# A change to a kernel

A Trainium2 kernel in raw Bass. Each change is traced through the code before it is run; then its result is given, and at the end why.

## The inputs

From the reference program:

~~~python
D_MODEL = 1024
BATCH = 1
SEQ = 256
DEPTH = 2
D_MIX = D_MODEL
N_MIXERS = 4
GROUP_W = D_MIX // N_MIXERS
MLA_HEADS = 4
MLA_V = GROUP_W // MLA_HEADS
MLA_NOPE = MLA_V
MLA_ROPE = MLA_NOPE // 2
MLA_Q_RANK = D_MODEL // 4
MLA_KV_RANK = D_MODEL // 8
ROPE_THETA = 10000.0
MAX_START = 4096
CONV_CH = GROUP_W
CONV_K = 3
GMLP_GROUPS = 4
GMLP_CHUNK = 128
NSA_HEADS = 4
NSA_DH = GROUP_W // NSA_HEADS
CMP_LEN = 32
CMP_STRIDE = 16
CMP_HIDDEN = 4 * NSA_DH
SEL_LEN = 64
N_SELECT = 16
WINDOW = 512
Q_BLOCK = 128
FORCE_SCORE = 1e4
D_FF = 7 * D_MODEL // 2
N_EXPERTS = 8
TOP_K = 2
EPS = 1e-6
NEG = -1e30
IN_SIZES = (MLA_Q_RANK, MLA_KV_RANK, MLA_ROPE,
            CONV_CH, CONV_CH, CONV_CH,
            GROUP_W, GROUP_W,
            NSA_HEADS * NSA_DH,
            NSA_DH, NSA_DH, NSA_DH, NSA_DH, NSA_DH, NSA_DH,
            NSA_HEADS * 3)
D_IN = sum(IN_SIZES)
kernel_name = 'hybrid_mla_conv_gmlp_nsa_moe'
~~~

The reference program's inputs, by name, type and shape:

~~~text
x: float32 [1, 256, 1024]
positions: int32 [1, 256]
attn_norm: float32 [2, 1024]
w_in: float32 [2, 1024, 2348]
mla_q_norm: float32 [2, 256]
mla_w_uq: float32 [2, 256, 384]
mla_kv_norm: float32 [2, 128]
mla_w_ukv: float32 [2, 128, 512]
conv_w: float32 [2, 3, 256]
gmlp_ln: float32 [2, 256]
gmlp_w_s: float32 [2, 4, 128, 128]
gmlp_b_s: float32 [2, 4, 128]
nsa_pe_k: float32 [2, 32, 64]
nsa_w1_k: float32 [2, 2048, 256]
nsa_w2_k: float32 [2, 256, 64]
nsa_pe_v: float32 [2, 32, 64]
nsa_w1_v: float32 [2, 2048, 256]
nsa_w2_v: float32 [2, 256, 64]
group_norm: float32 [2, 4, 256]
w_o: float32 [2, 1024, 1024]
ffn_norm: float32 [2, 1024]
dense_w_gate: float32 [1, 1024, 3584]
dense_w_up: float32 [1, 1024, 3584]
dense_w_down: float32 [1, 3584, 1024]
moe_router: float32 [1, 1024, 8]
moe_w_gate: float32 [1, 8, 1024, 3584]
moe_w_up: float32 [1, 8, 1024, 3584]
moe_w_down: float32 [1, 8, 3584, 1024]
final_norm: float32 [1024]
~~~

## The kernel

This version passes the check below. Parts that the changes do not touch are left out, as marked.

~~~python
from contextlib import ExitStack
import concourse.bass as bass
from concourse import mybir
ALU = mybir.AluOpType
ACT = mybir.ActivationFunctionType
F32 = mybir.dt.float32
F32R = mybir.dt.float32r
I32 = mybir.dt.int32
AX_X = mybir.AxisListType.X
P = 128
EPS = 1e-6
NEG = -1e30
HUGE = 3.0e38
NOPE, ROPE, HEADS = 64, 32, 4
# ... lines 15 to 22 left out
W = 512
RING = 3
PARTS = 3
def hybrid_trunk(nc, x, positions, rope_inv, attn_norm, w_in, mla_q_norm, mla_w_uq, mla_kv_norm, mla_w_ukv,
# ... lines 27 to 29 left out
    _, SEQ, D = x.shape
    L = attn_norm.shape[0]
    NB = SEQ // P
# ... lines 33 to 36 left out
    E = moe_w_gate.shape[1]
# ... lines 38 to 50 left out
    ORDER = [(0, 0, 0), (0, 0, 1), (1, 0, 0), (1, 0, 1)]
# ... lines 52 to 54 left out
    PIECES = len(ORDER)
# ... lines 56 to 62 left out
    SLOTS, FEW = P, P // 2
# ... lines 64 to 68 left out
    MAX_OVER = 2 * SEQ // (SLOTS + 1)
# ... lines 70 to 76 left out
    STEP_CHUNK = [MOE_CHUNKS[c] for _, c in STEPS]
# ... lines 78 to 111 left out
    with ExitStack() as ctx:
# ... lines 113 to 116 left out
        bank = [ctx.enter_context(nc.psum_tensor(f"bank{i}", [P, W], F32)) for i in range(8)]
# ... lines 118 to 162 left out
        junk = tsb("junk", [P, D])
# ... lines 164 to 181 left out
        xs = sb("xs", [P, NB, D])
# ... lines 183 to 212 left out
        fin_row = sb("fin_row", [P, D])
# ... lines 214 to 233 left out
        ms = sb("ms", [P, 16])
        rs = sb("rs", [P, 16])
# ... lines 236 to 244 left out
        rsg = sb("rsg", [P, 3, NB, E])
        cnt = sb("cnt", [P, 2])
# ... lines 247 to 256 left out
        cap = sb("cap", [P, E])
# ... lines 258 to 262 left out
        over_i = sb("over_i", [P, 1 + MAX_OVER], I32)
# ... lines 264 to 268 left out
        ggT = sb("ggT", [P, NB, P])
# ... lines 270 to 279 left out
        ye = y[:, 0, :]
# ... lines 281 to 303 left out
        s_achain = sem("scalar_chain")
        s_pchain = sem("pool_chain")
        s_ms = sem("mean_square_ready")
# ... lines 307 to 332 left out
        s_h = sem("residual_ready")
# ... lines 334 to 374 left out
        s_y = sem("groups_done")
# ... lines 376 to 385 left out
        s_over = sem("crowded_experts_known")
        s_rk = sem("ranks_in_psum")
        s_gm = sem("slot_matrices_ready")
        s_col = sem("expert_columns")
# ... lines 390 to 395 left out
        s_yadd = sem("expert_add_done")
        s_ysa = sem("expert_added")
        s_out = sem("output_stored")
# ... lines 399 to 407 left out
        m_ggp = sem("moe_gates_turned")
        m_ggT = sem("moe_gates_ready")
        m_ye = sem("moe_out_ready")
        m_ysp = sem("moe_scattered")
        m_add = sem("moe_added")
# ... lines 413 to 448 left out
        def split_schedule(split, silu, product, turned_out):
            for j in range(PIECES + 1):
# ... lines 451 to 458 left out
                if j < PIECES:
# ... lines 460 to 488 left out
                assert STEP_OF[NARROW_AT[NARROW_AT.index(e) - 1], MC - 1] <= m
        assert not any(STEP_NARROW[m] and STEP_NARROW[m + 1] for m in range(M - 1))
        def gather_bank(e, r):
            return bank[6 + r if e == 0 else 7 if e == 1 else 1 + 2 * r]
        SILU_AT = {last_piece(0, m): m for m in range(M)}
# ... lines 494 to 499 stand in the diff
            row_loads.append((vrows[row_at[name]:row_at[name] + n, :], src))
        def small(dst, src):
            small_loads.append((dst, src))
        row("attn", L * KT, attn_norm.rearrange("l (k p) -> (l k) p", p=P))
        row("ffn", L * KT, ffn_norm.rearrange("l (k p) -> (l k) p", p=P))
        row("q", L * QR // P, mla_q_norm.rearrange("l (k p) -> (l k) p", p=P))
        row("kv", L * KVR // P, mla_kv_norm.rearrange("l (k p) -> (l k) p", p=P))
        row("group", L * KT, group_norm.rearrange("l g (k p) -> (l g k) p", p=P))
        row("bs", L * 4, gmlp_b_s.rearrange("l g p -> (l g) p"))
        row("pe_k", L * 16, nsa_pe_k.rearrange("l (a b) d -> (l a) (b d)", b=2))
        row("pe_v", L * 16, nsa_pe_v.rearrange("l (a b) d -> (l a) (b d)", b=2))
        for b in range(NB):
            small(pos_i[:, b:b + 1], positions[0, b * P:(b + 1) * P].rearrange("(p o) -> p o", o=1))
        small(inv[:, :], rope_inv.to_broadcast([P, HALF]))
        small(ws_raw[:, :, :], gmlp_w_s.rearrange("l g i j -> i (l g) j"))
        for l in range(L):
            small(ln_row[:, l, :], gmlp_ln[l:l + 1, :].to_broadcast([P, GW]))
            small(cw_row[:, l, :], conv_w[l:l + 1].rearrange("l k c -> l (k c)").to_broadcast([P, 3 * GW]))
# ... lines 518 to 522 left out
        small(fin_row[:, :], final_norm.rearrange("(o n) -> o n", o=1).to_broadcast([P, D]))
# ... lines 524 to 532 left out
        def _(sp):
            def reader(q):
                l, j = divmod(q, MIX)
# ... lines 536 to 540 left out
            def load(q, dst, src):
                l, j = divmod(q, MIX)
                if j >= RING:
                    sp.wait_ge(*reader(q - RING))
                elif l:
                    sp.wait_ge(s_hi, PIECES - 2 * RING + 2 * (j + 1))
                    sp.wait_ge(s_lo, PIECES - 2 * RING + 2 * (j + 1))
                sp.dma_start(dst, src).then_inc(loaded[q % RING], 16)
            def tiled(q):
                return wtile[q % RING].rearrange("p (k n) -> p k n", k=KT)
            def load_mixer(l):
                q = chunk_mix[l]
                for j, (c, n) in enumerate(IN_CHUNKS):
                    if l == 0 and j == 1:
                        sp.wait_ge(s_rows, 16 * len(row_loads))
                    if l == 0 and j == RING:
                        for dst, src in small_loads:
                            sp.dma_start(dst, src).then_inc(s_small, 16)
                    src = w_in[l, :, c:c + n].rearrange("(k p) n -> p k n", p=P)
                    if q == 0:
                        sp.dma_start(half_chunk(0, 0, n), src[:, 0:KT // 2, :]).then_inc(s_first, 16)
                        sp.dma_start(half_chunk(0, 1, n), src[:, KT // 2:, :]).then_inc(loaded[0], 16)
# ... lines 563 to 572 left out
            def load_ffn(f, l, wg, wu, wd, g=0):
                for j, (part, n, hh) in enumerate(ORDER):
                    if j < 2 * RING:
                        sp.wait_ge(*reader(MIX * (l + 1) - RING + j // 2))
                    if j < 2 * RING and not isinstance(f, int):
                        sp.wait_ge(s_used, f * PIECES)
# ... lines 579 to 586 left out
                    sp.dma_start(piece_in[j % (2 * RING)].rearrange("p (k n) -> p k n", k=k),
                                 src.rearrange("(k p) n -> p k n", p=P)).then_inc(landed[j % (2 * RING)], 16)
            def load_experts():
                expert = [0] * E
                for j, (part, m, i) in enumerate(MOE_ORDER):
                    a, (c, n) = STEPS[m][0], STEP_CHUNK[m]
                    if a and (part, m, i) == (0, STEP_OF[a, 0], 0):
                        if a == 1:
                            sp.wait_ge(m_ord, 1)
                        expert[a] = sp.value_load(order_i[0:1, a:a + 1], min_val=0, max_val=E - 1)
                    if j >= MOE_SLOTS:
                        sp.wait_ge(s_used, PIECES + j - MOE_SLOTS + 1)
                    elif j < 2:
                        sp.wait_ge(*reader(MIX * L - RING))
                    elif j < 5:
                        sp.wait_ge(s_y, 2 * L - 1)
                    elif j < 5 + PARTS:
                        sp.wait_ge(s_y, 2 * L)
                    else:
                        sp.wait_ge(*reader(MIX * L - RING + (j - 3 - PARTS) // 2))
# ... lines 607 to 614 left out
                    sp.dma_start(MOE_IN[j % MOE_SLOTS].rearrange("p (k n) -> p k n", k=k),
                                 src.rearrange("(k p) n -> p k n", p=P)).then_inc(MOE_LANDED[j % MOE_SLOTS], 16)
            def load_moe(e, f, g):
                load_ffn(f, L - 1, *(w[0, bass.ds(e, 1), :, :].rearrange("o k n -> (o k) n")
                                     for w in (moe_w_gate, moe_w_up, moe_w_down)), g)
            for b in range(NB):
                sp.dma_start(h[:, b, :], x[0, b * P:(b + 1) * P, :]).then_inc(s_x[b], 16)
            sp.wait_ge(s_vz, 1)
            for dst, src in row_loads[1::2]:
                sp.dma_start(dst, src).then_inc(s_rows, 16)
            load_mixer(0)
            load_ffn(0, 0, dense_w_gate[0], dense_w_up[0], dense_w_down[0])
            load_mixer(1)
            load_experts()
            sp.wait_ge(s_over, 1)
            n_over = sp.value_load(over_i[0:1, 0:1], min_val=0, max_val=MAX_OVER)
            with sp.Fori(0, MAX_OVER) as i:
# ... lines 632 to 641 stand in the diff
            def link(ins):
                pc_n[0] += 1
                ins.then_inc(s_pchain, 1)
                pool.wait_ge(s_pchain, pc_n[0])
            pool.memset(vrows[:, :], 0.0).then_inc(s_vz, 1)
            for t, v in ((ident, 0.0), (amask, 0.0), (tri, 1.0), (ones, 1.0), (neghalf, -0.5), (hidR, 0.0),
                         (vcd, 0.0), (pc, 0.0), (shift, 0.0), (carry, 0.0), (cmask, 0.0), (cvalid, 1.0),
                         (cnt, 0.0)):
# ... lines 650 to 656 left out
            pool.sem_inc(s_ident, 1)
# ... lines 658 to 673 left out
            for r, a in enumerate(RANK_AT):
# ... lines 675 to 677 left out
            def root(src, dst, n, signal):
                link(pool.tensor_scalar(src, src, EPS, None, ALU.add))
                pool.tensor_tensor(dst, src, neghalf[:, 0:n], ALU.pow).then_inc(signal, 1)
            for l in range(L):
                pool.wait_ge(s_ms, l + 1)
                root(ms[:, 0:NB], rs[:, 0:NB], NB, s_rs)
                pool.wait_ge(s_cms, l + 1)
                root(ms[:, 2:2 + 2 * NB], rs[:, 2:2 + 2 * NB], 2 * NB, s_crs)
                if l == 0:
                    pool.wait_ge(s_wsc, 1)
                    pool.affine_select(out=wsT[:, :, :], in_=wsT[:, :, :], compare_op=ALU.is_ge, fill=0.0,
                                       base=0, pattern=[[0, L * 4], [1, P]],
                                       channel_multiplier=-1).then_inc(s_ws, 1)
                pool.wait_ge(s_mv, l + 1)
                root(mv[:, :, 1], rs[:, 6:6 + NB], NB, s_grs)
                pool.wait_ge(s_gms, 2 * l + 1)
                root(ms[:, 8:8 + 3 * NB], rs[:, 8:8 + 3 * NB], 3 * NB, s_gsc)
                pool.wait_ge(s_gms, 2 * l + 2)
                root(ms[:, 8 + 3 * NB:8 + 4 * NB], rs[:, 8 + 3 * NB:8 + 4 * NB], NB, s_gsc)
                for b in range(NB):
                    pool.wait_ge(s_hms, NB * l + b + 1)
                    root(ms[:, b:b + 1], rs[:, b:b + 1], 1, s_hrs)
            for e in range(E - 1):
                pool.wait_ge(m_ye, e + 1)
                if NARROW[e]:
                    for side in range(2):
                        pool.dma_start(parked[rows_before(e):rows_before(e + 1), side * W:(side + 1) * W],
                                       ye[side * FEW:(side + 1) * FEW, 0:W]).then_inc(m_park, 16)
                else:
                    pool.dma_start(parked[rows_before(e):rows_before(e + 1), :], ye).then_inc(m_park, 16)
            pool.wait_ge(m_park, 16 * parks_before(E - 1))
            pool.wait_ge(m_row, 1)
            for n in range(2 * NB):
                k, b = divmod(n, 2)
# ... lines 712 to 718 stand in the diff
            def mm(o, lhsT, rhs, start, stop):
                return nc.tensor.matmul(o, lhsT, rhs, start=start, stop=stop)
            def turn(o, src, n=P):
                return nc.tensor.transpose(o, src, ident[0:n, 0:n])
            def turn_residual(b, half, banks):
# ... lines 724 to 748 left out
            def turn_latents(l):
# ... lines 750 to 755 left out
                if l == 0:
                    pe.wait_ge(s_small, SMALL)
                    for g in range(L * 4):
# ... lines 759 to 1007 left out
            def ffn(f, blocks, c=0, g=0):
# ... lines 1009 to 1014 left out
                def piece(j):
                    part, n, hh = ORDER[j]
                    pe.wait_ge(s_lo, g * PIECES + (j + 1))
# ... lines 1018 to 1065 left out
            for l in range(L):
# ... lines 1067 to 1069 left out
                else:
                    pe.wait_ge(s_h, 2)
# ... lines 1072 to 1075 left out
                pe.wait_ge(s_h, 2 * l + 1)
# ... lines 1077 to 1081 left out
            for b in range(NB):
                for k in range(KT):
                    i = mm(bank[0][:, b * E:(b + 1) * E], xT[:, k, b * P:(b + 1) * P], w_r[:, k, :],
# ... lines 1085 to 1087 left out
            mm(bank[1][:, 0:E], tri[:, :], rsg[:, 1, 0, :], True, True)
            mm(bank[1][:, E:2 * E], tri[:, :], rsg[:, 1, 1, :], True, False)
            mm(bank[1][:, E:2 * E], ones[:, :], rsg[:, 1, 0, :], False, True)
            mm(bank[1][:, 2 * E:3 * E], ones[:, :], rsg[:, 1, 0, :], True, False)
            mm(bank[1][:, 2 * E:3 * E], ones[:, :], rsg[:, 1, 1, :], False, True).then_inc(s_rk, 1)
            def scatter(m):
                pe.wait_ge(s_ye, m + 1)
                for b in range(NB):
                    for half in range(2):
                        last = mm(bank[6 - 2 * b + half][:, :], ggT[:, b, :], ye[:, half * W:(half + 1) * W],
                                  True, True)
                last.then_inc(s_ysp, 1)
            def gather_expert(e, r):
# ... lines 1101 to 1106 left out
                if NARROW[e]:
                    for k in range(KT):
                        for b in range(NB):
                            last = mm(gather_bank(e, 0)[:, k * FEW:(k + 1) * FEW], xs[:, b, k * P:(k + 1) * P],
# ... lines 1111 to 1113 left out
                for k in range(KT // 2):
                    for b in range(NB):
                        kk_ = KT // 2 * r + k
                        last = mm(gather_bank(e, r)[:, k * P:(k + 1) * P], xs[:, b, kk_ * P:(kk_ + 1) * P],
                                  gm[:, b, :], b == 0, b == NB - 1)
                last.then_inc(m_xep, 1)
            def turn_gates_last():
                pe.wait_ge(m_gm, E)
                for b in range(NB):
# ... lines 1123 to 1133 stand in the diff
                if half == 0 and m and STEP_NARROW[m - 1]:
                    pe.wait_ge(m_hTh, turns_before(m))
                else:
                    past(pe, m_hTl, turns_before(m, low=True) + half)
                for k in range(STEP_CHUNK[m][1] // (2 * P) if STEP_NARROW[m] else 4):
                    last = turn(bank[6][:, k * P:(k + 1) * P], hid[:, half, k * P:(k + 1) * P])
                last.then_inc(m_hT, 1)
            def narrow_piece(j):
                part, m, i = MOE_ORDER[j]
                (e, chunk), n = STEPS[m], STEP_CHUNK[m][1]
                wide = n // 2
                w = MOE_IN[j % MOE_SLOTS]
                if part < 2:
# ... lines 1147 to 1154 left out
                    for k in range(ks):
                        for t in range(2):
                            kk_, at_ = i * ks + k, k * n + t * wide
                            last = mm(bank[2 * part][t * FEW:(t + 1) * FEW, 0:wide], xn[:, kk_, :],
                                      w[:, at_:at_ + wide], kk_ == 0, kk_ == KT - 1)
                else:
                    if i == 0:
                        pe.wait_ge(m_hTh, turns_before(m + 1))
                    if i == 0 and chunk == 0:
                        past(pe, m_ye, outs_before(e))
                    moe_landed(pe, j)
                    for k in range(2):
                        for side in range(2):
                            kk_, at_ = 2 * i + k, k * D + side * W
                            t, c = divmod(kk_, wide // P)
                            last = mm(bank[7][side * FEW:(side + 1) * FEW, :],
# ... lines 1171 to 1173 left out
            def moe_piece(j):
# ... lines 1175 to 1181 left out
                pe.wait_ge(s_lo, PIECES + WIDE_N[j] + 1)
# ... lines 1183 to 1230 left out
            pe.wait_ge(s_over, 1)
            n_over = pe.value_load(over_i[0:1, 0:1], min_val=0, max_val=MAX_OVER)
# ... lines 1233 to 1242 left out
        def _(act):
# ... lines 1244 to 1246 left out
            def copy(dst, src, scale=1.0):
                return nc.scalar.activation(dst, src, ACT.Copy, scale=scale)
            sq = [0]
            def square(src, scale, total):
                if sq[0]:
                    act.wait_ge(s_achain, sq[0])
                sq[0] += 1
                nc.scalar.activation(junk[:, 0:src.shape[-1]], src, ACT.Square, scale=scale,
                                     accum_out=total).then_inc(s_achain, 1)
            def squares_done(signal):
                act.wait_ge(s_achain, sq[0])
                act.sem_inc(signal, 1)
            def mean_squares():
                for b in range(NB):
                    square(h[:, b, :], D ** -0.5, ms[:, b:b + 1])
                squares_done(s_ms)
# ... lines 1263 to 1271 left out
            def split_moe(j):
                n = WIDE_N[j]
                moe_landed(act, j)
                act.wait_ge(s_used, PIECES + (WIDE_J[n - PARTS] if n >= PARTS else n - PARTS) + 1)
                copy(part_h[:, n % PARTS, :], MOE_IN[j % MOE_SLOTS]).then_inc(s_hi, 1)
            def in_high(l, p):
# ... lines 1278 to 1287 left out
                elif l and not hh:
                    act.wait_ge(s_used, PIECES)
# ... lines 1290 to 1310 left out
            for l in range(L):
# ... lines 1312 to 1329 left out
                for j, (c, n) in enumerate(IN_CHUNKS):
# ... lines 1331 to 1335 left out
                    copy(proj[:, 0, c:c + n], bank[4 + (NB * j) % 4][:, 0:n], rs[:, 0:1]).then_inc(s_pea, 1)
# ... lines 1337 to 1398 left out
                nc.scalar.activation(gexp[:, :, :], proj[:, :, NGL:END], ACT.Exp, scale=-1.0).then_inc(s_gex, 1)
# ... lines 1400 to 1405 left out
                for n, (kind, b, hs) in enumerate(UNITS):
# ... lines 1407 to 1411 left out
                    for j, hd in enumerate(hs):
                        i = nc.scalar.activation(
                            prob[:, n % 2, j * width:(j + 1) * width], bank[n % 2][:, j * width:(j + 1) * width],
                            ACT.Exp, bias=nmax[:, n % 2, j:j + 1],
                            accum_out=psums[:, kind, b * HEADS + hd:b * HEADS + hd + 1])
# ... lines 1417 to 1436 left out
                act.wait_ge(s_y, 2 * l + 1)
# ... lines 1438 to 1452 left out
                else:
# ... lines 1454 to 1459 left out
                    def ffn(f, blocks, c=0):
                        def silu(n):
                            act.wait_ge(s_used, f * PIECES + (AT[0, n, 1] + 1))
# ... lines 1463 to 1465 left out
                            for b in range(blocks):
                                i = nc.scalar.activation(sg[:, b, :], bank[b][:, :], ACT.Silu,
                                                         scale=rs[:, b:b + 1] if blocks == 2 else 1.0)
# ... lines 1469 to 1480 left out
            def rows_from(m):
                act.wait_ge(s_used, m * PIECES + (E + 2) * PIECES)
                copy(ye[:, 0:W], bank[4][:, :])
                copy(ye[:, W:], bank[5][:, :]).then_inc(s_ye, 1)
            def rows_out(n):
                act.wait_ge(s_xep, n + 1)
                for k in range(KT):
                    i = copy(xh[:, k, 0:P], bank[6 + k // 4][:, (k % 4) * P:(k % 4 + 1) * P],
                             columns("ffn", KT * (L - 1) + k))
                i.then_inc(s_xe, 1)
            def gates_out(n):
                act.wait_ge(s_ggp, n + 1)
                copy(ggT[:, :, :].rearrange("p b t -> p (b t)"), bank[3][:, 0:NB * P]).then_inc(s_ggT, 1)
            def rows_high(e, r):
                act.wait_ge(m_xep, rounds_before(e) + r + 1)
                if NARROW[e]:
                    for k in range(KT):
                        i = copy(xn[:, k, :], gather_bank(e, 0)[:, k * FEW:(k + 1) * FEW], columns("ffn", KT * (L - 1) + k))
# ... lines 1499 to 1501 left out
                for k in range(KT // 2):
                    kk_ = KT // 2 * r + k
                    i = copy(xh[:, kk_, side * P:(side + 1) * P], gather_bank(e, r)[:, k * P:(k + 1) * P],
                             columns("ffn", KT * (L - 1) + kk_))
                i.then_inc(m_xe, 1)
            def moe_silu(m):
                act.wait_ge(s_used, PIECES + last_piece(0, m) + 1)
                past(act, m_hid, m)
                if STEP_NARROW[m]:
                    wide = STEP_CHUNK[m][1] // 2
                    nc.scalar.activation(sg[:, 0, 0:wide], bank[0][:, 0:wide], ACT.Silu).then_inc(m_sg, 1)
# ... lines 1513 to 1516 left out
            def moe_turned(m, half):
                act.wait_ge(m_hT, turns_before(m) + half + 1)
                if STEP_NARROW[m]:
                    wide = STEP_CHUNK[m][1] // 2
                    copy(hTn[:, 0:wide], bank[6][:, 0:wide]).then_inc(m_hTh, 1)
                    return
                copy(hTh[:, half, :], bank[6][:, :]).then_inc(m_hTh, 1)
            def moe_out(e):
                act.wait_ge(s_used, PIECES + last_piece(2, STEP_OF[e, MC - 1]) + 1)
                past(act, m_park, 16 * parks_before(e))
# ... lines 1527 to 1533 stand in the diff
                copy(ggT[:, :, :].rearrange("p b t -> p (b t)"), bank[1][:, 0:NB * P]).then_inc(m_ggT, 1)
            rows_high(0, 0)
            rows_high(0, 1)
            for j in range(E * PIECES + 1):
                p = j - PARTS
# ... lines 1539 to 1544 left out
                        rows_high(GATHER_AT[p], r)
                if p == GATES_AT:
                    moe_gates()
                if p in OUT_AT:
                    moe_out(OUT_AT[p])
# ... lines 1550 to 1555 stand in the diff
                with act.If(n_over > i):
                    rows_out(i)
# ... lines 1558 to 1565 stand in the diff
            def link(ins):
                ch[0] += 1
                ins.then_inc(s_chain, 1)
                dve.wait_ge(s_chain, ch[0])
            def tt(o, a, b, op):
                return nc.vector.tensor_tensor(o, a, b, op)
# ... lines 1572 to 1576 left out
            link(nc.vector.tensor_reduce(fold[:, :], ident[:, :].rearrange("p (c r) -> p r c", c=4)[:, 0:16, :],
                                         AX_X, ALU.add))
            link(ts(w8[:, :], iota_s[:, 0:E], -1.0, float(E), ALU.mult, ALU.add))
            link(ts(rank_key[:, :], iota_s[:, 0:E], 0.0, float(1 << 16), ALU.is_equal, ALU.mult))
            link(tt(rank_key[:, :], rank_key[:, :], w8[:, :], ALU.add))
            def scale_rows(l):
                dve.wait_ge(s_xp, XB * (3 * l + 2))
                dve.wait_ge(s_hrs, NB * (l + 1))
                for b in range(NB):
                    i = ts(xs[:, b, :], h[:, b, :], rs[:, b:b + 1], None, ALU.mult)
                i.then_inc(s_xs, 1)
            def split(g, j):
                dve.wait_ge(s_hi, g * PIECES + (j + 1))
                tt(part_l[:, j % PARTS, :], piece_in[j % (2 * RING)], part_h[:, j % PARTS, :].bitcast(F32),
                   ALU.subtract).then_inc(s_lo, 1)
            def split_moe(j):
                n = WIDE_N[j]
                dve.wait_ge(s_hi, PIECES + n + 1)
                tt(MOE_LOW[j % MOE_SLOTS], MOE_IN[j % MOE_SLOTS], part_h[:, n % PARTS, :].bitcast(F32),
                   ALU.subtract).then_inc(s_lo, 1)
            def in_low(l, p):
                j, hh = divmod(p, 2)
                dve.wait_ge(s_inh, 2 * NIN * l + p + 1)
                n, k = IN_CHUNKS[j][1], 0 if p else 2
                tt(half_part(in_l, p, n)[:, k:, :], half_chunk(chunk_mix[l] + j, hh, n)[:, k:, :],
                   half_part(in_h, p, n)[:, k:, :].bitcast(F32), ALU.subtract).then_inc(s_inl, 1)
            def first_low(l):
                dve.wait_ge(s_fh, l + 1)
                tt(first[:, 1, :].rearrange("p (k n) -> p k n", k=2), half_chunk(chunk_mix[l], 0, W)[:, 0:2, :],
                   first[:, 0, :].rearrange("p (k n) -> p k n", k=2).bitcast(F32), ALU.subtract).then_inc(s_fl, 1)
            def scale_group(g):
                for b in range(NB):
                    c = 8 + NB * g + b
                    i = ts(xs[:, b, g * GW:(g + 1) * GW], y[:, b, g * GW:(g + 1) * GW], rs[:, c:c + 1], None,
# ... lines 1611 to 1622 left out
            for l in range(L):
# ... lines 1624 to 1749 left out
                for n in range(2, NU):
                    row_max(n)
                    if n == 2:
# ... lines 1753 to 1758 left out
                        tt(sc[:, :, 0:NC], sc[:, :, 0:NC], scm[:, :, None].to_broadcast([P, NB * HEADS, NC]),
                           ALU.subtract).then_inc(s_scm, 1)
# ... lines 1761 to 1805 left out
                tt(y[:, :, 3 * GW:], nsa_t[:, 0], nsa_t[:, 1], ALU.add).then_inc(s_y, 1)
# ... lines 1807 to 1814 left out
                for b in range(NB):
                    for j in range(2):
                        dve.wait_ge(s_wo, 4 * l + 2 * b + j + 1)
                        tt(h[:, b, j * W:(j + 1) * W], h[:, b, j * W:(j + 1) * W],
                           bank[WO_BANK[b][j]][:, :], ALU.add).then_inc(s_hb, 1)
                dve.wait_ge(s_hb, 4 * (l + 1))
                dve.sem_inc(s_h, 1)
                dve.sem_inc(s_y, 1)
# ... lines 1823 to 1825 left out
                else:
# ... lines 1827 to 1834 left out
                    def ffn(f, blocks, c=0, g=0):
                        def product(n):
                            dve.wait_ge(s_sg, c * FS + (n + 1))
                            dve.wait_ge(s_used, f * PIECES + (AT[1, n, 1] + 1))
# ... lines 1839 to 1856 left out
                    dve.wait_ge(s_used, PIECES)
                    for half in range(2):
                        for b in range(NB):
                            tt(h[:, b, half * W:(half + 1) * W], h[:, b, half * W:(half + 1) * W],
                               bank[4 + 2 * b + half][:, :], ALU.add).then_inc(s_hd, 1)
                    dve.wait_ge(s_hd, 2 * NB)
                    dve.sem_inc(s_h, 1)
                    dve.wait_ge(s_h, 2)
            dve.wait_ge(s_lp, 1)
            wide = [P, NB, E]
            link(tt(lg[:, :, :], bank[0][:, 0:NB * E].rearrange("p (b e) -> p b e", b=NB),
                    rs[:, 0:NB, None].to_broadcast(wide), ALU.mult))
            for k in range(2):
# ... lines 1870 to 1875 left out
                if k == 0:
                    link(ts(lg2[:, :, :], oh[:, 0], -HUGE, None, ALU.mult))
                    link(tt(lg2[:, :, :], lg2[:, :, :], lg[:, :, :], ALU.add))
            tt(gd[:, 0, :], top[:, 1, :], top[:, 0, :], ALU.subtract).then_inc(s_lm, 1)
            tt(rsg[:, 1], oh[:, 0], oh[:, 1], ALU.add).then_inc(s_sel, 1)
            dve.wait_ge(s_le, 1)
            link(ts(gd[:, 2, :], gd[:, 1, :], 1.0, None, ALU.add))
            link(nc.vector.reciprocal(gw[:, 0, :], gd[:, 2, :]))
            link(tt(gw[:, 1, :], gd[:, 1, :], gw[:, 0, :], ALU.mult))
            for k in range(2):
                link(tt(oh[:, k], oh[:, k], gw[:, k, :, None].to_broadcast(wide), ALU.mult))
            link(tt(rsg[:, 2], oh[:, 0], oh[:, 1], ALU.add))
            dve.wait_ge(s_rk, 1)
            nc.vector.tensor_copy(total[:, :], bank[1][:, NB * E:(NB + 1) * E])
            link(nc.vector.tensor_copy(rsg[:, 0].rearrange("p b e -> p (b e)"), bank[1][:, 0:NB * E]))
            def slots(n, key, done):
                ts(eqm[:, :], key, cnt[:, 0:1], None, ALU.is_equal).then_inc(s_col, 1)
                dve.wait_ge(s_col, COLS * n + 1)
                tt(pick[:, :, :], rsg[:, :, :, :].rearrange("p k b e -> p (k b) e"),
                   eqm[:, None, :].to_broadcast([P, 3 * NB, E]), ALU.mult).then_inc(s_col, 1)
                ts(cnt[:, 0:1], cnt[:, 0:1], 1.0, None, ALU.add).then_inc(s_col, 1)
                dve.wait_ge(s_col, COLS * n + 3)
                nc.vector.tensor_reduce(col[:, :], pick[:, :, :], AX_X, ALU.add).then_inc(s_col, 1)
                dve.wait_ge(s_col, COLS * n + 4)
# ... lines 1900 to 1905 left out
            COLS = 4
            def rows_low(n):
                dve.wait_ge(s_xe, n + 1)
                for k in range(KT):
                    i = nc.vector.scalar_tensor_tensor(
                        out=xl[:, k, 0:P], in0=bank[6 + k // 4][:, (k % 4) * P:(k % 4 + 1) * P],
                        scalar=columns("ffn", KT * (L - 1) + k), in1=xh[:, k, 0:P].bitcast(F32),
                        op0=ALU.mult, op1=ALU.subtract)
                i.then_inc(s_xl, 1)
            def add(m):
                dve.wait_ge(s_ysp, m + 1)
                for b in range(NB):
                    for half in range(2):
                        i = tt(h[:, b, half * W:(half + 1) * W], h[:, b, half * W:(half + 1) * W],
# ... lines 1920 to 1925 stand in the diff
                side = WIDE_AT.index(e) % 2
                for k in range(KT // 2):
                    kk_, cs = KT // 2 * r + k, slice(side * P, (side + 1) * P)
                    i = nc.vector.scalar_tensor_tensor(
                        out=xl[:, kk_, cs], in0=gather_bank(e, r)[:, k * P:(k + 1) * P],
                        scalar=columns("ffn", KT * (L - 1) + kk_), in1=xh[:, kk_, cs].bitcast(F32),
                        op0=ALU.mult, op1=ALU.subtract)
                i.then_inc(m_xl, 1)
            def moe_product(m):
                dve.wait_ge(m_sg, m + 1)
                dve.wait_ge(s_used, PIECES + last_piece(1, m) + 1)
                past(dve, m_hT, turns_before(m))
                if STEP_NARROW[m]:
                    wide = STEP_CHUNK[m][1] // 2
                    tt(hid[:, 0, 0:wide], bank[2][:, 0:wide], sg[:, 0, 0:wide], ALU.mult).then_inc(m_hid, 1)
# ... lines 1941 to 1944 left out
            def moe_turned(m, half):
                dve.wait_ge(m_hTh, turns_before(m) + half + 1)
                tt(hTl[:, half, :], bank[6][:, :], hTh[:, half, :].bitcast(F32), ALU.subtract).then_inc(m_hTl, 1)
            def token_rows():
                ts(stays[:, :], place[:, :], float(E - 1), None, ALU.is_lt)
                link(tt(keep[:, :, :], rsg[:, 0], cap[:, None, :].to_broadcast(wide), ALU.is_lt))
                link(tt(keep[:, :, :], keep[:, :, :], stays[:, None, :].to_broadcast(wide), ALU.mult))
                link(tt(rank_hot[:, :, :], rank_hot[:, :, :],
                        row_at_rank[:, None, :].to_broadcast([P, E, E]), ALU.mult))
                link(nc.vector.tensor_reduce(row_base[:, :], rank_hot[:, :, :], AX_X, ALU.add))
                link(tt(kval[:, :, :], row_base[:, None, :].to_broadcast(wide), rsg[:, 0], ALU.add))
# ... lines 1956 to 1958 left out
                for k in range(2):
                    if k:
                        link(ts(rt_a[:, :, :], oh[:, 1], 0.0, None, ALU.is_gt))
                    link(nc.vector.tensor_reduce(kgate[:, k, :], ksel[:, k], AX_X, ALU.add))
                    link(tt(ksel[:, k], rt_a[:, :, :], keep[:, :, :], ALU.mult))
                    link(tt(ksel[:, k], ksel[:, k], kval[:, :, :], ALU.mult))
                    link(nc.vector.tensor_reduce(krow_f[:, k, :], ksel[:, k], AX_X, ALU.add))
                nc.vector.tensor_copy(krow[:, :, :], krow_f[:, :, :]).then_inc(m_row, 1)
            def add_fetched(n):
                k, b = divmod(n, 2)
                dve.wait_ge(m_fetch[n], 16)
                past(dve, m_comb, n - 1)
                nc.vector.scalar_tensor_tensor(out=h[:, b, :], in0=fetched[n], scalar=kgate[:, k, b:b + 1],
# ... lines 1972 to 1980 stand in the diff
                split_moe(j)
            moe_rows_low(0, 0)
            moe_rows_low(0, 1)
            square = [P, E, E]
            link(nc.vector.scalar_tensor_tensor(out=rank_key[:, :], in0=total[:, :], scalar=float(E),
                                                in1=rank_key[:, :], op0=ALU.mult, op1=ALU.add))
            link(tt(rank_cmp[:, :, :], rank_key[:, None, :].to_broadcast(square),
                    rank_key[:, :, None].to_broadcast(square), ALU.is_gt))
            link(nc.vector.tensor_reduce(rank[:, :], rank_cmp[:, :, :], AX_X, ALU.add))
            link(tt(rank_hot[:, :, :], rank[:, :, None].to_broadcast(square),
                    iota_s[:, None, 0:E].to_broadcast(square), ALU.is_equal))
            link(tt(rank_cmp[:, :, :], rank_hot[:, :, :], rank_at[:, None, :].to_broadcast(square), ALU.mult))
            link(nc.vector.tensor_reduce(place[:, :], rank_cmp[:, :, :], AX_X, ALU.add))
            link(tt(rank_cmp[:, :, :], place[:, None, :].to_broadcast(square),
                    iota_s[:, 0:E, None].to_broadcast(square), ALU.is_equal))
            link(tt(rank_cmp[:, :, :], rank_cmp[:, :, :], iota_s[:, None, 0:E].to_broadcast(square), ALU.mult))
            link(nc.vector.tensor_reduce(order_f[:, :], rank_cmp[:, :, :], AX_X, ALU.add))
            nc.vector.tensor_copy(order_i[:, :], order_f[:, :]).then_inc(m_ord, 1)
            link(ts(cap[:, :], rank[:, :], float(E - NARROWS), float(FEW - SLOTS), ALU.is_ge, ALU.mult))
            link(ts(cap[:, :], cap[:, :], float(SLOTS), None, ALU.add))
            link(tt(okey[:, 0, :], total[:, :], cap[:, :], ALU.is_gt))
            link(nc.vector.tensor_tensor_scan(okey[:, 1, :], ones[:, 0:E], okey[:, 0, :], 0.0,
                                              ALU.mult, ALU.add))
            link(nc.vector.tensor_reduce(over_f[:, 0:1], okey[:, 1, :], AX_X, ALU.max))
            link(tt(okey[:, 0, :], okey[:, 0, :], okey[:, 1, :], ALU.mult))
            link(tt(over_e[:, :, :], okey[:, 0:1, :].to_broadcast([P, MAX_OVER, E]),
                    iota_s[:, 1:MAX_OVER + 1, None].to_broadcast([P, MAX_OVER, E]), ALU.is_equal))
            link(tt(over_e[:, :, :], over_e[:, :, :], iota_s[:, None, 0:E].to_broadcast([P, MAX_OVER, E]), ALU.mult))
            link(nc.vector.tensor_reduce(over_f[:, 1:], over_e[:, :, :], AX_X, ALU.add))
            nc.vector.tensor_copy(over_i[:, :], over_f[:, :]).then_inc(s_over, 1)
            for j in range(E * PIECES + 1):
# ... lines 2012 to 2017 left out
                    for r in range(2):
                        moe_rows_low(GATHER_AT[p], r)
                if p == ROWS_KNOWN_AT:
                    token_rows()
                if p in SLOTS_AT:
# ... lines 2023 to 2054 stand in the diff
        'moe_router', 'moe_w_gate', 'moe_w_up', 'moe_w_down', 'final_norm']
def kernel(**inputs):
    import numpy as _np
    import concourse.bacc as _bacc
    from concourse import mybir as _mybir
    from concourse.bass_utils import run_bass_kernel_spmd as _run
# ... lines 2061 to 2072 left out
~~~

## The check

Each version is built for the chip and then run in the instruction-level simulator with its race detector on. The run must end, and the outputs must be finite and agree with the reference within bounds. A version can fail by a data race, a semaphore race, a deadlock, NaN or inf, wrong values, a read of memory that it has not written, or a refusal by the build. The simulator fills memory that was never written with NaN and refuses most reads of bytes that still belong to an earlier tile.

## Change 1, to the kernel above

~~~diff
--- before.py
+++ after.py
@@ -494,6 +494,7 @@
         MULT_AT = {last_piece(1, m): m for m in range(M)}
         OUT_AT = {last_piece(2, STEP_OF[e, MC - 1]): e for e in range(E)}
         EARLY = PARTS
+        OUT_PARTS = ((0, 0, D), (1, 0, W), (1, W, W))
         row_loads = []
         small_loads = []
         def row(name, n, src):
@@ -632,10 +633,10 @@
                 with sp.If(n_over > i):
                     e = sp.value_load(over_i[0:1, bass.ds(i + 1, 1)], min_val=0, max_val=E - 1)
                     load_moe(e, i + (E + 1), i + (E + 1 - NARROWS))
-            for b in range(NB):
-                sp.wait_ge(s_y, 2 * L + b + 1)
-                sp.dma_start(out[0, b * P:(b + 1) * P, :], xs[:, b, :]).then_inc(s_out, 16)
-            sp.wait_ge(s_out, 16 * NB)
+            for i, (b, c, n) in enumerate(OUT_PARTS):
+                sp.wait_ge(s_y, 2 * L + i + 1)
+                sp.dma_start(out[0, b * P:(b + 1) * P, c:c + n], xs[:, b, c:c + n]).then_inc(s_out, 16)
+            sp.wait_ge(s_out, 16 * len(OUT_PARTS))
         @block.gpsimd
         def _(pool):
             pc_n = [0]
@@ -712,7 +713,7 @@
                 pool.indirect_dma_start(out=fetched[n], out_offset=None, in_=parked,
                                         in_offset=bass.IndirectOffsetOnAxis(ap=krow[:, k, b:b + 1], axis=0)
                                         ).then_inc(m_fetch[n], 16)
-            pool.wait_ge(s_ms, L + 1)
+            pool.wait_ge(s_h, 2 * L)
             root(ms[:, 0:NB], rs[:, 0:NB], NB, s_rs)
         @block.tensor
         def _(pe):
@@ -1123,11 +1124,12 @@
                     last = turn(bank[1][:, b * P:(b + 1) * P], gg[:, b, :])
                 last.then_inc(m_ggp, 1)
             def scatter_last(r):
+                half, b = divmod(r, 2)
+                if b == 0:
+                    pe.wait_ge(m_ye, E + half)
                 if r == 0:
-                    pe.wait_ge(m_ye, E)
                     pe.wait_ge(m_ggT, 1)
-                b, half = divmod(r, 2)
-                mm(bank[4 + r][:, :], ggT[:, b, :], ye[:, half * W:(half + 1) * W], True, True).then_inc(m_ysp, 1)
+                mm(bank[(6, 7, 4, 5)[r]][:, :], ggT[:, b, :], ye[:, half * W:(half + 1) * W], True, True).then_inc(m_ysp, 1)
             def turn_moe(m, half):
                 if half == 0:
                     pe.wait_ge(m_hid, m + 1)
@@ -1527,7 +1529,9 @@
                 if NARROW[e]:
                     copy(ye[:, 0:W], bank[7][:, :]).then_inc(m_ye, 1)
                     return
-                copy(ye[:, 0:W], bank[4][:, :])
+                i = copy(ye[:, 0:W], bank[4][:, :])
+                if e == E - 1:
+                    i.then_inc(m_ye, 1)
                 copy(ye[:, W:], bank[5][:, :]).then_inc(m_ye, 1)
             def moe_gates():
                 act.wait_ge(m_ggp, 1)
@@ -1550,6 +1554,11 @@
                 if j in WIDE_N and EARLY <= j:
                     split_moe(j)
             moe_out(E - 1)
+            for b in range(NB):
+                act.wait_ge(m_add, NB + b + 1)
+                square(h[:, b, :], D ** -0.5, ms[:, b:b + 1])
+            squares_done(s_ms)
+            squared = sq[0]
             act.wait_ge(s_over, 1)
             n_over = act.value_load(over_i[0:1, 0:1], min_val=0, max_val=MAX_OVER)
             with act.Fori(0, MAX_OVER) as i:
@@ -1558,8 +1567,13 @@
                     gates_out(i)
                     ffn(i + (E + 1), 1, i + 1)
                     rows_from(i)
-            act.wait_ge(s_h, 2 * L)
-            mean_squares()
+                    act.wait_ge(s_yadd, i + 1)
+                    for b in range(NB):
+                        act.wait_ge(s_achain, i * NB + (squared + b))
+                        nc.scalar.activation(junk[:, 0:D], h[:, b, :], ACT.Square, scale=D ** -0.5,
+                                             accum_out=ms[:, b:b + 1]).then_inc(s_achain, 1)
+                    act.wait_ge(s_achain, i * NB + (squared + NB))
+                    act.sem_inc(s_ms, 1)
         @block.vector
         def _(dve):
             ch = [0]
@@ -1920,6 +1934,7 @@
                                bank[6 - 2 * b + half][:, :], ALU.add)
                 i.then_inc(s_yadd, 1)
                 dve.wait_ge(s_yadd, m + 1)
+                dve.wait_ge(s_ms, m + (L + 2))
                 dve.sem_inc(s_ysa, 1)
             def moe_rows_low(e, r):
                 dve.wait_ge(m_xe, rounds_before(e) + r + 1)
@@ -1972,9 +1987,9 @@
                                                in1=h[:, b, :], op0=ALU.mult, op1=ALU.add).then_inc(m_comb, 1)
             def add_last(r):
                 dve.wait_ge(m_ysp, r + 1)
-                b, half = divmod(r, 2)
+                half, b = divmod(r, 2)
                 tt(h[:, b, half * W:(half + 1) * W], h[:, b, half * W:(half + 1) * W],
-                   bank[4 + r][:, :], ALU.add).then_inc(m_add, 1)
+                   bank[(6, 7, 4, 5)[r]][:, :], ALU.add).then_inc(m_add, 1)
             experts = iota_s[:, 0:E]
             slots(0, experts, m_gm)
             for j in AHEAD[1]:
@@ -2023,32 +2038,35 @@
                     e = SLOTS_AT[p]
                     dve.wait_ge(m_xep, rounds_before(e))
                     slots(e, place[:, :], m_gm)
+                if j == E * PIECES - 1:
+                    add_fetched(0)
                 if j in WIDE_N and EARLY <= j:
                     split_moe(j)
-            for n in range(2 * NB):
+            for n in range(1, 2 * NB):
                 add_fetched(n)
+            dve.wait_ge(s_col, COLS * E)
+            dve.wait_ge(m_ggp, 1)
+            link(tt(rsg[:, 0], rsg[:, 0], cap[:, None, :].to_broadcast(wide), ALU.subtract))
+            link(nc.vector.memset(cnt[:, :], 1.0))
+            dve.wait_ge(s_over, 1)
+            n_over = dve.value_load(over_i[0:1, 0:1], min_val=0, max_val=MAX_OVER)
             dve.wait_ge(m_comb, 2 * NB)
             for r in range(4):
                 add_last(r)
             dve.wait_ge(m_add, 4)
             dve.sem_inc(s_ysa, 1)
-            dve.wait_ge(m_ggp, 1)
-            dve.wait_ge(s_col, COLS * E)
-            link(tt(rsg[:, 0], rsg[:, 0], cap[:, None, :].to_broadcast(wide), ALU.subtract))
-            link(nc.vector.memset(cnt[:, :], 1.0))
-            dve.wait_ge(s_over, 1)
-            n_over = dve.value_load(over_i[0:1, 0:1], min_val=0, max_val=MAX_OVER)
             with dve.Fori(0, MAX_OVER) as i:
                 with dve.If(n_over > i):
                     slots(i + E, okey[:, 0, :], s_gm)
                     rows_low(i)
                     ffn(i + (E + 1), 1, i + 1, i + (E + 1 - NARROWS))
                     add(i)
+            dve.wait_ge(s_ms, L + 1)
             dve.sem_inc(s_h, 1)
             dve.wait_ge(s_rs, L + 1)
-            for b in range(NB):
-                nc.vector.scalar_tensor_tensor(out=xs[:, b, :], in0=h[:, b, :], scalar=rs[:, b:b + 1],
-                                               in1=fin_row[:, :], op0=ALU.mult, op1=ALU.mult).then_inc(s_y, 1)
+            for b, c, n in OUT_PARTS:
+                nc.vector.scalar_tensor_tensor(out=xs[:, b, c:c + n], in0=h[:, b, c:c + n], scalar=rs[:, b:b + 1],
+                                               in1=fin_row[:, c:c + n], op0=ALU.mult, op1=ALU.mult).then_inc(s_y, 1)
 _INS = ['x', 'positions', 'rope_inv', 'attn_norm', 'w_in', 'mla_q_norm', 'mla_w_uq', 'mla_kv_norm', 'mla_w_ukv',
         'conv_w', 'gmlp_ln', 'gmlp_w_s', 'gmlp_b_s', 'nsa_pe_k', 'nsa_w1_k', 'nsa_w2_k', 'nsa_pe_v', 'nsa_w1_v',
         'nsa_w2_v', 'group_norm', 'w_o', 'ffn_norm', 'dense_w_gate', 'dense_w_up', 'dense_w_down',
~~~

### Trace

1. Hunks in order.
- `OUT_PARTS`: three tuples (b, c, n).
- SP tail: waits on `s_y`, three stores, `s_out` 48.
- Pool tail: `s_ms` wait becomes `s_h, 2 * L`.
- PE `scatter_last`: order half-major, banks 6,7,4,5, `m_ye` waits E and E+1.
- ACT `moe_out`: extra `m_ye` increment for e = 7.
- ACT: squares after `moe_out(E - 1)`, waiting on `m_add`; squares again inside the overflow loop, waiting on `s_yadd` and `s_achain`.
- DVE `add`: new `s_ms` wait.
- DVE `add_last`: same order and banks as PE.
- DVE: `add_fetched(0)` moves into the piece loop; `rsg`, `cnt` and `n_over` work moves ahead; `s_ms` wait before `s_h`; three output parts.

2. Outputs. L = 2, NB = 2. `s_y` gets two increments a layer (after the y group add, and with `s_h`), so 4 at the tail. The three final instructions bring 5, 6, 7; SP waits 2L+i+1 = 5, 6, 7. The parts are (0, 0:1024), (1, 0:512), (1, 512:1024): all of both blocks. `s_out` ends at 48, the value awaited, so the shared semaphore is read only at its full count. The reused Python name `i` in SP follows the end of its Fori.

3. Can the halved `m_ye` let PE read `ye` early? Experts 0 to 6 give 7 increments. For e = 7 the bank 4 copy gives 8, the bank 5 copy 9. PE r = 0: (half, b) = (0, 0), waits 8, reads `ye[:, 0:W]`. r = 1: (0, 1), same half. r = 2: (1, 0), waits 9, reads the upper half. r = 3 follows. If expert 7 were narrow only one increment would come, but `scatter_last` already reads full 512-column halves over all partitions of it, while the narrow layout packs sides into partitions; so position 7 is wide. Pool waits `m_ye` only up to E-1 = 7, and `outs_before(e)` concerns earlier experts, so the ninth increment disturbs no printed wait.

4. Banks. r = 0 writes bank 6, r = 1 bank 7, while ACT may still read bank 5: different banks. r = 2 writes bank 4, r = 3 bank 5, after `m_ye` 9, which both copies have passed. Bank 6 was last used for `turn` results, read by ACT (`m_hTh`) and DVE (`m_hTl`); the down pieces that fill banks 4 and 5 consume those copies. Their exact waits are left out, but ACT's copy of bank 4 waits for the last down piece, whose operands are both copies. Bank 7 was read in a narrow `moe_out`, counted in `m_ye`. The Trainium skill's PSUM page calls any two engines in one bank and quadrant at once a collision; DVE reads bank 6 after `m_ysp` 1 while PE writes 7, so none meets.

5. `add_last(r)` uses (0,0), (0,1), (1,0), (1,1) as (half, b), matching PE bank for bank. ACT waits `m_add` 3 for b = 0: r = 0 and r = 2 cover h[:, 0]. It waits 4 for b = 1: r = 1, r = 3. While it reads block 0, DVE r = 3 writes block 1. Disjoint bytes.

6. Does `add_fetched(0)` in the loop hang DVE? It needs `m_fetch[0]`; Pool issues that after `m_ye` 7, all parks, and `m_row`. `token_rows` is issued in the same DVE loop at `ROWS_KNOWN_AT`, left out. At j = E*PIECES-1 DVE has done the splits up to j-1 and the tasks up to p = j-3. Expert 6's output needs only pieces up to its last down piece; expert 7 is wide and its closing step has gate, up and down pieces after it, more than three. The exact order is left out, but ACT and PE can reach `moe_out(6)` without the last split if that holds. Pool waits on nothing from the tail. For n = 0 `past(dve, m_comb, -1)` is the same call as earlier. `add_fetched(1..3)` then run in order, and `m_comb` 4 is awaited before `add_last`; h has same-engine dependence closed by that wait.

7. Moved `rsg`/`cnt` block. `s_col` COLS*E is awaited, so `slots` reads of `rsg`, `cnt` are complete; `token_rows` reads were linked. `m_ggp` comes from PE after `m_gm` E, with no dependence on `m_add`; ACT needs the same signal at `GATES_AT`, before `moe_out(7)`. No cycle. `over_i` is read after `s_over`; it is not written later.

8. ACT tail without overflow: waits `m_add` 3, squares into ms[:, 0]; waits 4, ms[:, 1]; `squares_done` gives `s_ms` = L+1 = 3. DVE waits 3, raises `s_h` from 3 to 4. Pool waits 4, reads ms, writes rs, `s_rs` 3. Ordering ACT to Pool passes through DVE's wait. Pool's earlier in-place update of ms[:, b] finished before `s_hrs`, which DVE awaited in `scale_rows` long before `m_add`. No cycle: DVE's additions need PE and Pool fetches only.

9. Overflow loop, i = 0. Could DVE overwrite h while ACT squares it? `add(0)` needs `s_ysp` 1, after `s_ye` 1, issued by ACT after `squares_done` waited on the chain. Closed. `add(0)` gives `s_yadd` 1; ACT waits 1, then `s_achain` squared+0 and squared+1 before its two squares, squared+2 after, and `s_ms` = 4. DVE waits m+L+2 = 4. For i = 1: waits squared+2, +3, +4, `s_ms` 5, DVE 5. The last possible trip keeps the same step. Skipped trips are a suffix, since the test is n_over > i. Python's `sq[0]` is not advanced inside the loop, and no later square uses it.

10. `junk` is now written while SP may load overflow pieces. Does `piece_in` share it? Its allocation is left out. Layer 0 loads `piece_in` on reader waits alone, with the residual squares still to come, which makes an overlap implausible. Extra MoE slots may reuse mixer scratch, but their last readers precede `moe_out(7)`, and `fetched` readers precede `m_add`. DVE's `slots` beside the first squares writes small tiles of its own. The residual chance stays in the omitted aliases.

11. xs is overwritten by the tail after `s_rs`; every gather from it ended before the final h additions. The output instruction keeps its SBUF operands, now sliced at column 512, fp32 aligned.

12. Weighing: no fault followed. The riskiest new access is ACT's square of h inside the overflow loop against the next `add`; `dve.wait_ge(s_ms, m + (L + 2))` closes it. What remains is the omitted aliasing of `junk` and the piece order behind `add_fetched(0)`. The forecast is that the version passes.

Verdict before the run: it passes the check (chance of passing: 83 in 100).

### Result

The version passed the check. It also gave the right result on a Trainium2 chip.

## Why change 1 passed

A near version failed with a data race:

~~~text
PsumBankConflict: PSUM bank conflict (core 0): PE WRITE(bank5) and the earlier Activation READ(bank5) both use PSUM bank 5, partitions 0-31, and nothing orders them: the earlier instruction is Activation instruction #684 and engine PE is only synchronized with Activation instructions through #683.
Prior Instruction I-10987 : ACT Activation out=[dt.float32@y_set+512:[[2048, 128], [1, 512]]] in=[dt.float32@bank5_set:[[512, 128], [1, 512]], 0, 1, 0] func=ActivationFunctionType.Copy  update:S[moe_out_ready]++1
[cut]
~~~

From that version to this one:

~~~diff
--- before.py
+++ after.py
@@ -1130,5 +1130,5 @@
                 if r == 0:
                     pe.wait_ge(m_ggT, 1)
-                mm(bank[4 + r][:, :], ggT[:, b, :], ye[:, half * W:(half + 1) * W], True, True).then_inc(m_ysp, 1)
+                mm(bank[(6, 7, 4, 5)[r]][:, :], ggT[:, b, :], ye[:, half * W:(half + 1) * W], True, True).then_inc(m_ysp, 1)
             def turn_moe(m, half):
                 if half == 0:
@@ -1990,5 +1990,5 @@
                 half, b = divmod(r, 2)
                 tt(h[:, b, half * W:(half + 1) * W], h[:, b, half * W:(half + 1) * W],
-                   bank[4 + r][:, :], ALU.add).then_inc(m_add, 1)
+                   bank[(6, 7, 4, 5)[r]][:, :], ALU.add).then_inc(m_add, 1)
             experts = iota_s[:, 0:E]
             slots(0, experts, m_gm)
~~~

The easiest place to break is the start of `scatter_last`. For the last expert, ACT now raises `m_ye` to 8 after copying bank 4 and to 9 only after copying bank 5. PE issues r = 0 and r = 1 on 8 alone, so both can run while ACT still reads bank 5.

The line that keeps this right is `mm(bank[(6, 7, 4, 5)[r]][:, :], ...)`. The two products issued on 8 go to banks 6 and 7. Banks 4 and 5 are written at r = 2 and r = 3, after `pe.wait_ge(m_ye, E + half)` has required 9.

The near version used `bank[4 + r]`, so r = 1 wrote bank 5 on the count of 8. Its message names PE WRITE(bank5) against the Activation READ(bank5) that copies into the upper half of `ye` and increments moe_out_ready. PE was synchronized only through #683, one short of #684. The PE instruction is not named; r = 1 follows from the code.

The deciding rule is the skill's PSUM rule that two engines must not be in one bank and quadrant at once, and the message applies it. The kernel before the change also used `bank[4 + r]`. There its single `m_ye` increment for this expert sat on the second copy, so `pe.wait_ge(m_ye, E)` covered both reads.

The trace in hindsight. The forecast was right. Steps 3 and 4 decided it: r = 0 and r = 1 wait for 8 and use banks 6 and 7, r = 2 waits for 9 before bank 4. Step 12 nevertheless ranked ACT's overflow-loop square as the riskiest access; the near run points to the bank choice.

Step 4 on the last wide users of bank 6, step 6 on the piece order after expert 6, step 7 on `GATES_AT`, and step 10 on what `junk` shares all rested on left-out lines or a guess. The pass settles, for this run, the doubts about a hang at `add_fetched(0)` and about a conflict through `junk`. Whether the check's inputs entered the overflow loop is not shown.

To carry over. When one completion count is split so that a consumer can start after the first of two PSUM reads, check which banks the consumer writes at the earlier count, not only which SBUF half it reads.
